# A change to a kernel

A Trainium2 kernel in raw Bass. Each change is traced through the code before it is run; then its result is given, and at the end why.

## The inputs

From the reference program:

~~~python
D_MODEL = 1024
BATCH = 1
SEQ = 512
DEPTH = 2
N_MIXERS = 2
N_HGRN_LAYERS = (DEPTH + 1) // 2
N_DSA_LAYERS = DEPTH // 2
HGRN_EXPAND = 128
HGRN_HEADS = D_MODEL // HGRN_EXPAND
HGRN_DK = HGRN_EXPAND
HGRN_DV = D_MODEL // HGRN_HEADS
HGRN_CHUNK = 32
ATT_HEADS = 16
ATT_HEAD_DIM = D_MODEL // ATT_HEADS
ATT_KV_HEADS = 2
ATT_GROUP = ATT_HEADS // ATT_KV_HEADS
IDX_HEADS = 8
IDX_HEAD_DIM = 64
TOPK_MAX = 256
Q_BLOCK = 128
DSA_SPLITS = (ATT_HEADS * ATT_HEAD_DIM, ATT_KV_HEADS * ATT_HEAD_DIM, ATT_KV_HEADS * ATT_HEAD_DIM,
              IDX_HEADS * IDX_HEAD_DIM, IDX_HEAD_DIM, IDX_HEADS)
DSA_IN_WIDTH = sum(DSA_SPLITS)
REL_BUCKETS = 32
REL_MAX_DIST = 128
D_FF = 2816
CONV_WIDTH = 3
EPS = 1e-6
NEG_BIG = -1e30
TINY = 1e-30
N_MIXERS_2 = 3
GRID_W = 64
N_HEADS = 16
HEAD_DIM = D_MODEL // N_HEADS
N_KV_HEADS = 4
ROPE_THETA = 10000.0
HY_ORDER = 2
HY_EMB_DIM = 33
HY_FILTER_WIDTH = 64
HY_FAST_DECAY = 0.3
HY_SLOW_DECAY = 1.5
HY_TARGET = 1e-2
S5_GROUP = 16
def setup_inputs(seed=0):
    out = dict(first_inputs(seed))
    for name, value in second_inputs(seed + 1).items():
        if name != "x":
            out[name + "_2"] = value
    return out
def setup_inputs(seed=0):
    import zlib
    import numpy as np
    out = dict(_drawn_inputs(seed))
    spreads = {}
    factors = {'rel_bias': 4.501,
     'ffn_conv_b': 3.834,
     'norm1_g_2': 4.652,
     'norm2_g_2': 6.547,
     'final_g_2': 2.957,
     'attn_q_gain_2': 8.0,
     'attn_k_gain_2': 8.0,
     'hy_conv_b_2': 4.749,
     'hy_f_b1_2': 4.105,
     'hy_f_b2_2': 3.017,
     'hy_f_freq_2': 8.0,
     'ffn_conv_b_2': 8.0}
    for name, (base, spread) in spreads.items():
        noise = np.random.default_rng([zlib.crc32(name.encode()), seed]).standard_normal(out[name].shape)
        drawn = base * np.exp(spread * noise) if base else spread * noise
        out[name] = __import__('jax').numpy.asarray(drawn.astype(out[name].dtype))
    for name, factor in factors.items():
        out[name] = (out[name] * factor).astype(out[name].dtype)
    return out
~~~

## The kernel

This version passes the check below. Parts that the changes do not touch are left out, as marked.

~~~python
import math
from contextlib import ExitStack
import numpy as np
import concourse.bass as bass
from concourse import mybir
F = mybir.dt.float32
R = mybir.dt.float32r
ALU = mybir.AluOpType
ACTF = mybir.ActivationFunctionType
AX_X = mybir.AxisListType.X
MUL, ADD, SUB = ALU.mult, ALU.add, ALU.subtract
L = 512
D = 1024
NT = D // 128
DFF = 2816
CW = 2048
NRAW, NW = 3, 3
# ... lines 18 to 24 left out
GROUPS = ((0, 4), (4, 8), (8, 11))
# ... lines 26 to 62 left out
    at = 0
# ... lines 64 to 73 left out
def shape_constants():
# ... lines 75 to 87 left out
    large = 16 + (np.log(nf / f32(16)) / f32(math.log(8.0)) * f32(16)).astype(np.int32)
    bucket = np.where(dist < 16, dist, np.minimum(large, 31))
    c["onehot"] = (np.arange(32)[:, None] == bucket[None, :]).astype(f32)
    n_freq = 16
    inv = (f32(1.0) / (f32(10000.0) ** (np.arange(n_freq, dtype=f32) / f32(n_freq)))).astype(f32)
    pos = np.arange(L)
    ang = np.concatenate([(pos // 64).astype(f32)[:, None] * inv, (pos % 64).astype(f32)[:, None] * inv], axis=1)
    pair = (np.arange(128) % 64) // 2
    c["cos"] = np.cos(ang).astype(f32)[:, pair].T
    c["sin"] = np.sin(ang).astype(f32)[:, pair].T
    g = np.arange(128) // 64
    c["pairs"] = (g[:, None] == np.arange(2)[None, :]).astype(f32)
    perm = np.zeros((128, 128), f32)
    i = np.arange(0, 128, 2)
# ... lines 102 to 108 stand in the diff
    a2 = (w[:, None] * fr[None, :]).astype(f32)
    z = np.concatenate([tl[:, None], np.cos(a2), -np.sin(a2)], axis=1).astype(f32)
    c["zT"] = z[order].T
    deltas = np.abs(np.linspace(math.log(1e-2) / 1.5, math.log(1e-2) / 0.3, D, dtype=f32))
# ... lines 113 to 122 stand in the diff
    return {k: np.ascontiguousarray(v, dtype=f32) for k, v in c.items()}
class Nothing:
    def then_inc(self, sem, by):
        return self
def nothing(*a, **k):
    return Nothing()
class Eng:
    def __init__(self, e):
        self.e, self.seen = e, {}
    def wait_ge(self, sem, value):
        if self.e is not None and self.seen.get(sem, 0) < value:
            self.seen[sem] = value
            self.e.wait_ge(sem, value)
    @property
    def matmul(self):
        return self.e.matmul if self.e else nothing
# ... lines 139 to 145 left out
    def copy(self):
        return self.e.copy if self.e else nothing
# ... lines 148 to 151 left out
    def tensor_tensor(self):
        return self.e.tensor_tensor if self.e else nothing
    @property
    def tensor_scalar(self):
        return self.e.tensor_scalar if self.e else nothing
# ... lines 157 to 187 left out
    def mark(self, name, *events, by=1):
        self.total[name] = self.total.get(name, 0) + by
        for event in events:
            self.value[event] = (name, self.total[name])
        self.newest[name.split("_")[0]] = (name, self.total[name])
        return (self.handles[name] if self.handles else None), by
    def end(self, engine, stage):
        self.value["end", stage, engine] = self.newest[engine]
    def at(self, *event):
        if self.counted is None:
            return None, 0
        name, value = self.counted[event]
        return self.handles[name], value
def stream_plan(A):
    items = []
    def cols(w, c0, n, k0=0, k1=None):
# ... lines 204 to 206 left out
        placed, at = [], 0
# ... lines 208 to 270 left out
def build(nc, A, out):
    ctx = ExitStack()
    with ctx:
# ... lines 274 to 277 left out
        banks8 = ctx.enter_context(nc.psum_tensor("ps", [128, 8, 512], F))
        ps = [banks8[:, b, :] for b in range(8)]
# ... lines 280 to 282 left out
        ident, ones = sb([128, 128]), sb([128, 128])
# ... lines 284 to 294 left out
        hhf, hlf = sb([128, NT, L]), sb([128, NT, L])
        whf, wlf = ([sb([128, CW]) for _ in range(NW)] for _ in range(2))
# ... lines 297 to 306 left out
        with ExitStack() as st:
            H = Memory()
# ... lines 309 to 372 left out
        fw, iv = items["hy", "fw"], items["hy", "iv"]
        fwm, ivm = (raw[it["r"]][:, :].rearrange("p (k n) -> p k n", n=1024) for it in (fw, iv))
        keep, hold = iv["i"] % NW, (fw["i"] + 2) % NW
        Y.a1, Y.aT, Y.w3 = rb[0][0:64, :], rb[0], rb[1]
        Y.zt = Y.F2[0:33, 0:L]
        Y.Yt = acc4
        Y.y = [t[hold][:, :].rearrange("p (f q c) -> p f q c", f=2, q=4) for t in (whf, wlf)]
        Y.abs = Y.F2[:, :].rearrange("p (w t c) -> p w t c", w=2, t=4)
        Y.sizes = Y.abs[:, 0]
        Y.KK = wlf[keep][:, :].rearrange("p (f q c) -> p f q c", f=2, q=4)
        Y.XX = whf[keep][:, 0:1024].rearrange("p (q c) -> p q c", q=4)
        Y.A4s = [whf[keep][:, 1024:2048].rearrange("p (q c) -> p q c", q=4), Y.A4b[:, :].rearrange("p (q c) -> p q c", q=4)]
        Y.sdz = [t[:, 0:6, :].rearrange("p a l -> p (a l)").rearrange("p (w t c) -> p w t c", w=3, t=4) for t in (hhf, hlf)]
# ... lines 386 to 391 stand in the diff
            return ((4, 5), (6, 7) if name == "KK" and i == 0 else (0, 1))[ft]
        def token_bank(i, half):
# ... lines 394 to 399 stand in the diff
            if n in (0, 1):
                wt = lambda tap, tile: v("cw0", 132 * n + 44 * tap + tile)
                bias = lambda tile: v("cb0", 44 * n + tile)
                return (wt, bias), (lambda tap, tile: wt(tap, AF + tile), lambda tile: bias(AF + tile)), 2
            m = n - 2
            return (lambda tap, tile: v("cw1", 66 * m + 22 * tap + tile), lambda tile: v("cb1", 22 * m + tile)), None, 1
        def taps(dst, src, offset):
            found = []
            for tap in range(3):
                sh = tap - offset
                if sh < 0:
                    found.append((tap, dst[:, -sh:L], src[:, 0:L + sh]))
                elif sh > 0:
                    found.append((tap, dst[:, 0:L - sh], src[:, sh:L]))
            return found
        def alternate(t, n, first, second, step=1):
# ... lines 416 to 425 left out
        mark, at = signals.mark, signals.at
        def pe_program(pe):
            mark, at, end = signals.mark, signals.at, signals.end
            freed = [None] * 8
            def wait_bank(b):
                for event in freed[b] or ():
                    pe.wait_ge(*at(*event))
# ... lines 433 to 445 left out
            def project(sem, key, banks, done, then, tile=None, ready=None, rows=None, cols=(0, 1)):
# ... lines 447 to 454 left out
                for k in rows:
                    for event in ready(k):
                        pe.wait_ge(*at(*event))
                    for j in cols:
                        bk = banks[j]
                        c = slice(128 * j, 128 * j + 128)
                        last = k == it["kt"] - 1
                        m = product(ps[bk][:, :], [((a[:, k, c], b[:, k, c]), tile(k))], k == 0, last)
                        if last:
                            m.then_inc(*mark(sem, done[j], *([("used", key)] if j == 1 else [])))
                            freed[bk] = then[j]
            def project_half(key, j, half, bank, rows, ready, tile=None):
# ... lines 467 to 472 left out
                for k in rows:
                    for event in ready(k):
                        pe.wait_ge(*at(*event))
# ... lines 476 to 478 left out
            def project_tokens(key, c0, n, o, tt, ready):
# ... lines 480 to 482 left out
                for k in range(NT):
                    for event in ready(k):
                        pe.wait_ge(*at(*event))
# ... lines 486 to 513 left out
            def halved_end(sem, r, key, banks, ready, tile, squared):
                kt = items[key]["kt"]
                stage, i = NEXT[r]
                for j in range(2):
                    b = banks[1][j]
                    wait_bank(b)
                    project_half(key, j, 0, b, range(kt), ready, tile).then_inc(*mark(sem, ("res", r, 6 + j, 0)))
# ... lines 521 to 560 left out
            def last_end(sem, key, banks, ready, tile):
                kt = items[key]["kt"]
# ... lines 563 to 608 left out
                                m.then_inc(*mark(sem, done[n][j], *([("used", key)] if j == len(own) - 1 else [])))
# ... lines 610 to 790 left out
            def ffn(n):
# ... lines 792 to 813 left out
                def down(gi):
                    q0, q1 = GROUPS[gi]
                    t0 = 2 * q0
                    last = gi == len(GROUPS) - 1
# ... lines 818 to 976 left out
            def attention():
# ... lines 978 to 1021 left out
                for tt in range(4):
# ... lines 1023 to 1027 left out
                    if c0:
                        m.then_inc(*mark("pe_attn", ("av_mm", half), *([("used", ("attn", "v"))] if half else [])))
# ... lines 1030 to 1052 left out
            def hyena():
                ready = lambda k: [("h", "hy", k, "hi"), ("h", "hy", k, "lo")]
                def filters(i):
                    pe.wait_ge(*at("negated", i))
                    pe.wait_ge(*at("delayed"))
                    for lt in range(4):
                        b = filter_bank(i, lt)
                        wait_bank(b)
                        pe.matmul(ps[b][:, :], Y.aT[:, 128 * lt:128 * lt + 128], Y.w3[:, :], start=True, stop=True).then_inc(
                            *mark("pe_hy", ("filter_mm", i, lt)))
                        freed[b] = [("filter", i, lt)]
                def filter_norm(i):
                    b = norm_bank(i)
                    pe.wait_ge(*at("sizes", i))
                    wait_bank(b)
                    for ct in range(2):
                        for lt in range(2):
# ... lines 1070 to 1089 stand in the diff
                        b = token_bank(i, half)
                        wait_bank(b)
                        for t in range(2):
                            for ct in range(2):
# ... lines 1094 to 1100 stand in the diff
                    pe.wait_ge(*at("raw", ("hy", "iv")))
                    for ft in range(2):
                        pe.wait_ge(*at("folded", i, ft))
                        for ct in range(2):
                            b = 6 + ct
                            cs = slice(128 * ct, 128 * ct + 128)
                            wait_bank(b)
                            for half, (qc, qs) in enumerate(((0, 3), (2, 1))):
# ... lines 1109 to 1112 left out
                            if ft == 1:
                                m.then_inc(*mark("pe_hy", ("out_mm", i, ct), *([("used", ("hy", "iv"))] if i == 7 and ct == 1 else [])))
# ... lines 1115 to 1117 left out
                for c in range(2, 12):
                    project("pe_hy", ("hy", "in", c), ((2, 3), (0, 1))[c % 2], [("u_mm", 2 * c + i) for i in range(2)],
                            [[("u", 2 * c + i)] for i in range(2)], ready=ready)
                    if c in (3, 6):
# ... lines 1122 to 1126 left out
                        else:
                            pe.wait_ge(*at("sine", 0))
                            pe.wait_ge(*at("w2"))
                            m = pe.matmul(ps[4][:, :], Y.w2[:, :], Y.a1, start=True, stop=True)
                        m.then_inc(*mark("pe_hy", ("a_mm", c // 6)))
                        freed[4] = [("a_read", c // 6)]
                    elif c == 7:
                        filters(0)
                    elif c == 9:
# ... lines 1136 to 1156 stand in the diff
                residual("pe_hy", 14, [("hy", "out", j) for j in range(4)], ((2, 3), (4, 5)),
                         lambda k: [("h", "hy_o", k, "hi"), ("h", "hy_o", k, "lo")], amid=(4, lambda: invert(7)))
                end("pe", "hy")
            begin()
            end("pe", "begin")
# ... lines 1162 to 1171 left out
        def act_program(act):
# ... lines 1173 to 1176 left out
            def split(number):
# ... lines 1178 to 1184 left out
                elif it["before"] is not None:
                    act.wait_ge(*at("used", by_number[it["before"]]["key"]))
# ... lines 1187 to 1189 left out
            def rms(dst, bank, n, done, name):
                act.wait_ge(*at(*done))
                act.activation(dst, ps[bank][:, 0:dst.shape[1]], ACTF.Sqrt, bias=eps[:, 0:1], scale=1024.0 / n).then_inc(
# ... lines 1193 to 1234 left out
            def squares(r, j, gain):
                if j == 4:
                    act.activation(warm[:, :], eps[:, :], ACTF.Sqrt).then_inc(*mark("act_stat"))
                for i in ((0, 1) if gain else (0,)):
                    g = v("final_norm", j) if i else 1.0
                    act.wait_ge(*at("x", r, j))
                    dst = (ht if i else sq)[1 if j in (0, 5, 7) else 0]
# ... lines 1242 to 1247 left out
                    act.activation(dst[:, :], x[:, j, :], ACTF.Square, scale=g).then_inc(*mark("act_sq", ("sq", r, i, j)))
# ... lines 1249 to 1294 left out
            def hgrn():
# ... lines 1296 to 1343 left out
                def collect(h, n):
# ... lines 1345 to 1355 left out
                    dst, src = (H.SO[:, 0:512], slice(0, 512)) if n == 8 else (H.SO[:, 512:768], slice(0, 256))
# ... lines 1357 to 1481 left out
            def dsa(before):
# ... lines 1483 to 1491 left out
                act.activation(S.ident[:, :], ident[:, :], ACTF.Copy).then_inc(*mark("act_dsa", ("ident_r",)))
                act.wait_ge(*at("ki_mm"))
                act.copy(S.ki[0:64, :], ps[2][0:64, :]).then_inc(*mark("act_dsa", ("ki",)))
                act.copy(S.relu[0][64:72, :], ps[2][64:72, :]).then_inc(*mark("act_dsa", ("wi_row",)))
                for i in range(2):
                    act.wait_ge(*at("qi_mm", i))
                    act.copy(S.qi[:, i, :], ps[i][:, :]).then_inc(*mark("act_dsa", ("qi", i)))
# ... lines 1499 to 1501 left out
                for n in range(24):
                    if n == 12:
                        for i in range(2):
                            act.wait_ge(*at("qi_mm", 2 + i))
                            act.copy(S.qi[:, 2 + i, :], ps[(3, 7)[i]][:, :]).then_inc(*mark("act_dsa", ("qi", 2 + i)))
# ... lines 1507 to 1514 left out
                act.copy(S.k2[:, 0, :], ps[0][:, :]).then_inc(*mark("act_dsa", ("dk",)))
                act.wait_ge(*at("vt_mm"))
                act.copy(S.P[0][:, :], ps[1][:, :]).then_inc(*mark("act_dsa", ("vt",)))
# ... lines 1518 to 1522 left out
                for c in range(4):
# ... lines 1524 to 1527 left out
                    if c == 0:
                        act.wait_ge(*at("v_turned"))
                        act.copy(S.V[:, :, :].rearrange("p a b -> p (a b)"), ps[7][:, :]).then_inc(*mark("act_dsa", ("dv",)))
# ... lines 1531 to 1550 left out
            def attention(before):
# ... lines 1552 to 1570 left out
                for half in range(2):
                    act.wait_ge(*at("av_mm", half))
                    act.copy(T.V[:, 2 * half:2 * half + 2, :].rearrange("p a b -> p (a b)"), ps[2 + half][:, :]).then_inc(*mark("act_attn", ("av", half)))
# ... lines 1574 to 1589 left out
            def hyena(before):
                fence(before)
                def filter_sizes(i):
                    act.wait_ge(*at("filter", i, 3))
                    if i:
                        act.wait_ge(*at("norm_mm", i - 1))
                        m = act.activation(Y.abs[:, :], Y.sdz[i % 2][:, 0:2], ACTF.Abs)
                    else:
# ... lines 1598 to 1610 stand in the diff
                        if i >= 3:
                            act.wait_ge(*at("XX_mm", i - 2, 1, 1))
                        else:
                            act.wait_ge(*at("used", ("hy", "in", 11 if i else 9)))
                        src = ps[token_bank(i, half)][:, :].rearrange("p (t c) -> p t c", t=2)
                        act.copy(sdz(i, 2)[:, 2 * half:2 * half + 2], src).then_inc(*mark("act_hy", ("z", i, half)))
                def skip(i):
                    o, cq = divmod(i, 4)
                    for ct in range(2):
                        j = 2 * cq + ct
                        act.wait_ge(*at("u_out", j) if o else at("u", j))
                        if i:
                            act.wait_ge(*at("uo", i - 1, ct))
                        act.activation(Y.tv[ct][:, :], Y.u[:, j, :], ACTF.Copy, scale=v("skip", 8 * o + j)).then_inc(*mark("act_hy", ("skip", i, ct)))
                def high(j):
                    act.wait_ge(*at("uo", 4 + j // 2, j % 2))
                    act.wait_ge(*at("XX_mm", 6, 1, 1))
                    act.activation(hh[:, j, :], Y.u[:, j, :], ACTF.Copy).then_inc(*mark("act_h", ("h", "hy_o", j, "hi")))
                for c in range(12):
                    for i in range(2):
                        t, b = 2 * c + i, ((2, 3), (0, 1))[c % 2][i]
                        act.wait_ge(*at("u_mm", t))
                        act.activation(Y.u[:, t, :], ps[b][:, :], ACTF.Identity, bias=v("hy_cb", t), scale=v("hy_cw", 24 + t)).then_inc(
                            *mark("act_hy", ("u_0", t)))
                    if c in (3, 6):
                        act.wait_ge(*at("angle", c // 6))
                        n = (64, 128)[c // 6]
                        act.activation(rb[0][0:n, :], Y.F2[0:n, 1024:1024 + L], ACTF.Sin).then_inc(*mark("act_hy", ("sine", c // 6)))
                    if c < 9:
                        ahead(("hy", "in", c))
                    if c == 8:
                        filter_sizes(0)
# ... lines 1643 to 1659 stand in the diff
                        split(items["hy", "out", 0]["i"])
                    elif i == 6:
                        for j in range(4):
                            high(j)
                for j in range(4, 8):
                    high(j)
# ... lines 1666 to 1690 left out
        def dve_program(dve):
# ... lines 1692 to 1695 left out
            def step(*name):
                return mark("dve_step", name)
            def split_low(number):
# ... lines 1699 to 1703 left out
                dve.tensor_tensor(wl[w][:, 0:n], raw[it["r"]][:, 0:n], wh[w][:, 0:n].bitcast(F), SUB).then_inc(*mark("dve_lo", ("lo", it["key"])))
# ... lines 1705 to 1708 left out
            def low(dst, src, high, sem, name):
                dve.wait_ge(*at(*name, "hi"))
                dve.tensor_tensor(dst, src, high.bitcast(F), SUB).then_inc(*mark(sem, (*name, "lo")))
# ... lines 1712 to 1780 left out
            def modulated(r, layer, gain, first, then):
                stage, base = NEXT[r][0], 48 * layer + 8 * first
                dve.wait_ge(*at("mod", 2 if layer else 1, ADA[2 if layer else 1][2] - 1))
                dve.tensor_scalar(g1c[:, :], mod[:, base + 8:base + 16], 1.0, None, ADD).then_inc(*step("g1", stage, 0))
                dve.wait_ge(*at("g1", stage, 0))
                dve.tensor_tensor(g1c[:, :], g1c[:, :], v(gain, 8 * layer, 8), MUL).then_inc(*step("g1", stage, 1))
                dve.wait_ge(*at("g1", stage, 1))
                normalise_halves(r, lambda j: g1c[:, j:j + 1], base, then)
            def accumulate(r, j, gain):
                for i in ((0, 1) if gain else (0,)):
                    one, total = ht if i else sq
# ... lines 1792 to 1856 left out
            def hgrn():
# ... lines 1858 to 1877 left out
                def level(h, n):
# ... lines 1879 to 1889 left out
                    if n < 8:
                        dve.wait_ge(*at("level", h, n))
                        both = alternate(H.XP[i], n, 0, L + bl)
# ... lines 1893 to 1947 left out
            def ffn(n, before):
# ... lines 1949 to 1953 left out
                def conv(cv, tile, b, dst, name):
                    dve.wait_ge(*at(name + "_0", n, tile))
                    found = taps(dst, ps[b], offset)
                    for k, (tap, o, i) in enumerate(found):
                        last = k == len(found) - 1
# ... lines 1959 to 2103 left out
            def end_and_modulated():
# ... lines 2105 to 2110 left out
                one, two = (rb[i][:, 0:128] for i in range(2))
# ... lines 2112 to 2114 left out
                dve.tensor_tensor(two, one, ps[OTHER][:, 0:128], MUL).then_inc(*step("mean", "half"))
                dve.wait_ge(*at("mean", "half"))
                dve.tensor_tensor(two, two, one, MUL).then_inc(*mark("dve_stat", ("mean", "attn")))
                dve.wait_ge(*at("rms", "attn"))
                dve.reciprocal(two, two).then_inc(*step("second"))
                dve.wait_ge(*at("second"))
                dve.scalar_tensor_tensor(two, two, 32.0, one, MUL, MUL).then_inc(*mark("dve_stat", ("inverse", "attn")))
# ... lines 2122 to 2126 left out
            def attention(before):
                fence(before)
                waiting = dict(middle=[], end=[])
                def rotate_middle(n):
# ... lines 2131 to 2134 left out
                    else:
# ... lines 2136 to 2138 left out
                        dve.tensor_scalar(nr, r, -4.0, None, MUL).then_inc(*step("minus", n))
# ... lines 2140 to 2147 left out
                    dve.tensor_tensor(T.t2[i][:, :], ps[b2][:, :], T.sin[:, :], MUL).then_inc(*mark("dve_attn", ("rot_sin", n)))
                    dve.tensor_tensor(T.qg[i][:, :], T.qg[i][:, :], T.cos[:, :], MUL).then_inc(*mark("dve_attn", ("rot_cos", n)))
                    dve.wait_ge(*at("rot_cos", n))
                    if n < 2:
                        dve.tensor_tensor(T.t2[i][:, :], T.t2[i][:, :], T.qg[i][:, :], ADD).then_inc(*mark("dve_attn", ("rot_t", n)))
                    else:
                        dve.tensor_tensor(T.q[:, n - 2, :], T.t2[i][:, :], T.qg[i][:, :], ADD).then_inc(*mark("dve_attn", ("rot_t", n), ("rot", n)))
# ... lines 2155 to 2198 left out
            def hyena(before):
# ... lines 2200 to 2204 left out
                def sine(n, bias):
# ... lines 2206 to 2208 left out
                    dve.tensor_scalar(t, ps[4][0:rows, :], bias, v("freq")[0:rows], ADD, MUL).then_inc(*mark("dve_hy", ("a_read", n)))
                    dve.wait_ge(*at("a_read", n))
                    dve.tensor_scalar(k, t, 1.0 / (2 * math.pi), MAGIC, MUL, ADD).then_inc(*step("turns", n, 0))
                    dve.wait_ge(*at("turns", n, 0))
                    dve.tensor_scalar(k, k, -MAGIC, None, ADD).then_inc(*step("turns", n, 1))
                    for c, cst in enumerate((C1, C2, C3)):
                        dve.wait_ge(*at("turns", n, c + 1))
                        dve.scalar_tensor_tensor(t, k, -cst, t, MUL, ADD).then_inc(*step("turns", n, c + 2))
                    dve.wait_ge(*at("turns", n, 4))
                    dve.tensor_scalar(t, t, 3.1415925, -3.1415925, ALU.min, ALU.max).then_inc(*mark("dve_hy", ("angle", n)))
                def filters(i):
                    if i == 0:
                        dve.wait_ge(*at("sine", 1))
                    elif i < 3:
                        dve.wait_ge(*at("used", ("hy", "in", 11)))
# ... lines 2224 to 2226 left out
                    for lt in range(4):
                        b = filter_bank(i, lt)
                        dve.wait_ge(*at("filter_mm", i, lt))
                        if i:
                            m = dve.tensor_tensor(Y.sdz[i % 2][:, 0:2, lt, :], ps[b][:, :].rearrange("p (w c) -> p w c", w=2),
                                                  Y.dec[:, lt:lt + 1, :].broadcast_to([128, 2, 256]), MUL)
                        else:
                            dve.tensor_tensor(sdz(0, 0)[:, lt, :], ps[b][:, 0:256], Y.dec[:, lt, :], MUL).then_inc(*step("filter", 0, lt))
                            m = dve.tensor_tensor(sdz(0, 1)[:, lt, :], ps[b][:, 256:512], Y.dec[:, lt, :], MUL)
                        m.then_inc(*mark("dve_hy", ("filter", i, lt)))
# ... lines 2237 to 2244 stand in the diff
                    dve.reciprocal(Y.inv[:, c], ps[norm_bank(i)][:, 0:2]).then_inc(*mark("dve_hy", ("norm", i)))
# ... lines 2246 to 2263 stand in the diff
                        b, j, t = 6 + ct, 2 * cq + ct, Y.tv[ct]
                        tw = t[:, :].rearrange("p (t two) -> p two t", two=2)
                        dve.wait_ge(*at("skip", i, ct))
                        dve.wait_ge(*at("out_mm", i, ct))
                        dve.wait_ge(*at("inverse_norm", i))
                        c = 2 * (i % 4) + ct
# ... lines 2270 to 2279 stand in the diff
                    Xv, Av = (t.rearrange("p (f w) c -> p f w c", w=2) for t in (XX, A4))
                    kc, ks = (Kv[:, :, w:w + 1, :].broadcast_to([128, 2, 2, 256]) for w in range(2))
                    dve.wait_ge(*at("XX", i, ft, "all"))
                    dve.wait_ge(*at("KK", i, ft, "all"))
                    if i:
                        dve.wait_ge(*at("yt_sin", i - 1, ft))
                    dve.tensor_tensor(Av, Xv, kc, MUL).then_inc(*mark("dve_hy", ("product_c", i, ft)))
                    dve.wait_ge(*at("product_c", i, ft))
                    dve.tensor_tensor(Xv, Xv, ks, MUL).then_inc(*mark("dve_hy", ("product_s", i, ft)))
# ... lines 2289 to 2291 left out
                    dve.tensor_tensor(Y.Yv[:, 0], Av[:, :, 0, :], Xv[:, :, 1, :], SUB).then_inc(*mark("dve_hy", ("yt_cos", i, ft)))
                    dve.tensor_tensor(Y.Yv[:, 1], Av[:, :, 1, :], Xv[:, :, 0, :], ADD).then_inc(*mark("dve_hy", ("yt_sin", i, ft)))
                def folded(i, ft):
# ... lines 2295 to 2298 left out
                    dve.tensor_tensor(UV[:, 0], Y.Yv[:, :, 0, :], Y.Yv[:, :, 1, :], ADD).then_inc(*mark("dve_hy", ("uv", i, ft, 0)))
                    dve.tensor_tensor(UV[:, 1], Y.Yv[:, :, 0, :], Y.Yv[:, :, 1, :], SUB).then_inc(*mark("dve_hy", ("folded", i, ft)))
                for c in range(12):
                    for i in range(2):
                        t, b = 2 * c + i, ((2, 3), (0, 1))[c % 2][i]
                        dve.wait_ge(*at("u_0", t))
                        dve.scalar_tensor_tensor(Y.u[:, t, 1:L], ps[b][:, 0:L - 1], v("hy_cw", t), Y.u[:, t, 1:L], MUL, ADD).then_inc(
                            *mark("dve_hy", ("u_1", t)))
                        dve.wait_ge(*at("u_1", t))
                        dve.scalar_tensor_tensor(Y.u[:, t, 0:L - 1], ps[b][:, 1:L], v("hy_cw", 48 + t), Y.u[:, t, 0:L - 1], MUL, ADD).then_inc(
# ... lines 2309 to 2319 left out
                    elif c == 10:
                        dve.wait_ge(*at("used", ("hy", "in", 10)))
                        for ft in range(2):
                            transform("KK", 0, ft, Y.KK[:, ft])
                dve.wait_ge(*at("used", ("hy", "in", 11)))
# ... lines 2325 to 2376 left out
        def pool_program(pool):
# ... lines 2378 to 2381 left out
            def low(dst, src, high, sem, name):
                pool.wait_ge(*at(*name, "hi"))
                pool.tensor_tensor(dst, src, high.bitcast(F), SUB).then_inc(*mark(sem, (*name, "lo")))
            def low_weight(key):
# ... lines 2386 to 2388 left out
                pool.tensor_tensor(wl[w][:, 0:n], raw[it["r"]][:, 0:n], wh[w][:, 0:n].bitcast(F), SUB).then_inc(*mark("pool_lo", ("lo", it["key"])))
# ... lines 2390 to 2425 left out
                end("pool", "dsa")
            def attention():
                scale("attn", T)
                end("pool", "attn")
            def hyena(before):
# ... lines 2431 to 2439 stand in the diff
            hgrn()
            ffn(0, "hgrn")
            dsa()
            ffn(1, "dsa")
            attention()
# ... lines 2445 to 2447 left out
        def sp_program(sp):
# ... lines 2449 to 2452 left out
            def load(name, dst, src):
                sp.dma_start(dst, src).then_inc(*mark(f"ld_{name}", (name,), by=16))
            def weight(number):
# ... lines 2456 to 2458 left out
                if it["special"]:
                    for event in it["raw_free"]:
                        sp.wait_ge(*at(*event))
# ... lines 2462 to 2506 left out
            w3 = items["hy", "out", 0]["i"]
            sp.wait_ge(*at("spread", "hy", 1))
            for i in range(8):
                o, cq = divmod(i, 4)
                if i:
                    sp.wait_ge(*at("filter_mm", i - 1, 3))
                for d_ in range(2):
                    for twice in range(2):
                        c = 2048 * o + 1024 * d_ + 256 * cq
                        sp.dma_start(Y.w3[64 * d_:64 * d_ + 64, 256 * twice:256 * twice + 256], A["hy_f_w3_2"][0][:, c:c + 256]).then_inc(
# ... lines 2517 to 2519 left out
                sp.dma_start(Y.dec[:, :, :], A["c_decay"][:, :, 256 * cq:256 * cq + 256]).then_inc(*mark("ld_dec", ("dec", i), by=16))
# ... lines 2521 to 2590 left out
~~~

## The check

Each version is built for the chip and then run in the instruction-level simulator with its race detector on. The run must end, and the outputs must be finite and agree with the reference within bounds. A version can fail by a data race, a semaphore race, a deadlock, NaN or inf, wrong values, a read of memory that it has not written, or a refusal by the build. The simulator fills memory that was never written with NaN and refuses most reads of bytes that still belong to an earlier tile. The race detector takes semaphore waits and drains, with what follows from them, as order. Queue order serves between TensorE's matmuls and transposes, except in the row-tile case below; on another engine it does not order a compute instruction's write after an earlier compute instruction's read, whatever the distance. It also counts as data races, when nothing orders them, two engines on one PSUM bank and 32-partition quadrant, reads included; two matmuls from different row tiles of one tiling mode into one bank and quadrant; and two Pool instructions in which different Q7 cores both read or both write the same 16 partitions, the cores being counted from each operand's start partition. A wait on an engine's compute instruction covers its earlier compute instructions. Most reads of SBUF or PSUM bytes last written under another tensor's name are refused, padding included.

## Change 1, to the kernel above

~~~diff
--- before.py
+++ after.py
@@ -102,7 +102,7 @@
     perm[i + 1, i] = -1.0
     perm[i, i + 1] = 1.0
     c["perm"] = perm
-    order = np.concatenate([np.arange(0, L, 2), np.arange(1, L, 2)])
+    order = np.concatenate([np.arange(r, L, 4) for r in (0, 2, 1, 3)])
     tl = np.linspace(0.0, 1.0, L, dtype=f32)
     w = (f32(2.0 * math.pi) * np.arange(L, dtype=f32) / f32(L)).astype(f32)
     fr = np.linspace(1e-4, 15, 16, dtype=f32)
@@ -113,10 +113,15 @@
     decay = np.exp(-tl[:, None] * deltas[None, :]).astype(f32)
     c["decay"] = decay[order].reshape(4, 128, D).transpose(1, 0, 2)
     om = 2 * np.pi * (np.arange(256) + 0.5) / 1024
+    fw = np.zeros((256, 1024))
+    for lt, r in enumerate((0, 2, 1, 3)):
+        phase = np.outer(np.arange(r, L, 4), om[0:128])
+        fw[0:128, 256 * lt:256 * lt + 128], fw[0:128, 256 * lt + 128:256 * lt + 256] = np.cos(phase), np.sin(phase)
+    mirrored = np.outer(np.arange(3, L, 4), om[255:127:-1])
+    fw[128:256, 0:128], fw[128:256, 128:256] = np.cos(mirrored), np.sin(mirrored)
+    c["fw"] = fw.astype(f32)
+    om = np.concatenate([om[0:128], om[255:127:-1]])
     ev, od = np.arange(0, L, 2), np.arange(1, L, 2)
-    fw = np.concatenate([np.cos(np.outer(ev, om)), np.cos(np.outer(od, om)),
-                         np.sin(np.outer(ev, om)), np.sin(np.outer(od, om))], axis=1)
-    c["fw"] = fw.astype(f32)
     iv = np.concatenate([np.cos(np.outer(om, ev)), np.cos(np.outer(om, od)),
                          np.sin(np.outer(om, ev)), np.sin(np.outer(om, od))], axis=1)
     c["iv"] = iv.astype(f32)
@@ -386,6 +391,8 @@
         Y.first = [t.rearrange("p (t c) -> p t c", t=4) for t in (Y.A4b[:, :], acc4[:, :], whf[fw["i"] % NW][:, 0:1024])]
         Y.Yv = Y.Yt[:, :].rearrange("p (w f c) -> p w f c", w=2, f=2)
         Y.ef, Y.tv = [sq[0], sq[1]], [ht[0], ht[1]]
+        Y.even = {"XX": hhf[:, 6:8, :], "KK": hlf[:, 6:8, :]}
+        Y.even_first = whf[keep][:, 0:1024].rearrange("p (a l) -> p a l", a=2)
         def filter_bank(i, lt):
             return ((6, 7, 2, 3) if i else (4, 5, 6, 7))[lt]
         def transform_banks(name, i, ft):
@@ -394,6 +401,8 @@
             return (2 if i else 6) + half
         def norm_bank(i):
             return 2 if i else 4
+        def even_parts(name, i):
+            return Y.even[name] if name == "XX" or i else Y.even_first
         def sdz(i, w):
             return Y.sdz[i % 2][:, w] if i else Y.first[w]
         def conv_weights(n):
@@ -1070,20 +1079,30 @@
                             m = pe.matmul(ps[b][:, ct:ct + 1], Y.sizes[:, lt, 128 * ct:128 * ct + 128], ones[:, 0:1], start=lt == 0, stop=lt == 1)
                     m.then_inc(*mark("pe_hy", ("norm_mm", i)))
                     freed[b] = [("norm", i)]
-                def transform(name, i, ft, srcs):
+                def transform(name, i, srcs):
                     pe.wait_ge(*at("raw", ("hy", "fw")))
-                    for half, b in enumerate(transform_banks(name, i, ft)):
+                    direct, other = (lambda lt, sine: fwm[:, 0, 256 * lt + 128 * sine:256 * lt + 128 * sine + 128]), lambda sine: fwm[:, 1, 128 * sine:128 * sine + 128]
+                    for t in range(2):
+                        b = transform_banks(name, i, t)[0]
                         wait_bank(b)
-                        for q, sc in ((half, srcs[0]), (2 + half, srcs[1])):
-                            cols = slice(256 * q + 128 * ft, 256 * q + 128 * ft + 128)
-                            o = ps[b][:, 0:256] if q < 2 else ps[b][:, 256:512]
-                            for kt in range(2):
-                                m = pe.matmul(o, fwm[:, kt, cols], sdz(i, sc)[:, 2 * half + kt, :], start=kt == 0, stop=kt == 1)
-                        m.then_inc(*mark("pe_hy", (name + "_mm", i, ft, half)))
-                        freed[b] = [(name, i, ft, "even" if half == 0 else "all")]
-                def filter_transform(i, ft):
+                        for sine in range(2):
+                            m = pe.matmul(ps[b][:, 256 * sine:256 * sine + 256], direct(t, sine), sdz(i, srcs[sine])[:, t, :], start=True, stop=True)
+                        m.then_inc(*mark("pe_hy", (name + "_mm", i, t, 0)))
+                        freed[b] = [(name, i, t, "even")]
+                    for ft in range(2):
+                        b = transform_banks(name, i, ft)[1]
+                        wait_bank(b)
+                        for sine in range(2):
+                            one = direct(2, 1 - sine) if ft else direct(2, sine)
+                            three = other(sine) if ft else direct(3, sine)
+                            o = ps[b][:, 256 * sine:256 * sine + 256]
+                            pe.matmul(o, one, sdz(i, srcs[sine])[:, 2, :], start=True, stop=False)
+                            m = pe.matmul(o, three, sdz(i, srcs[sine])[:, 3, :], start=False, stop=True)
+                        m.then_inc(*mark("pe_hy", (name + "_mm", i, ft, 1)))
+                        freed[b] = [(name, i, ft, "all")]
+                def filter_transform(i):
                     pe.wait_ge(*at("filter", i, 3))
-                    transform("KK", i, ft, (0, 1))
+                    transform("KK", i, (0, 1))
                 def tokens(i):
                     cq = i % 4
                     for half in range(2):
@@ -1094,7 +1113,7 @@
                                 j = 2 * cq + ct
                                 pe.wait_ge(*at("u_out", j) if i >= 4 else at("u", j))
                                 m = pe.transpose(ps[b][:, 256 * t + 128 * ct:256 * t + 128 * ct + 128],
-                                                 Y.u[:, j, half + 256 * t:256 * t + 256:2], ident[:, :])
+                                                 Y.u[:, j, half + 2 * t:L:4], ident[:, :])
                         m.then_inc(*mark("pe_hy", ("z_mm", i, half)))
                         freed[b] = [("z", i, half)]
                 def invert(i):
@@ -1136,21 +1155,18 @@
                         filter_norm(0)
                         tokens(0)
                     elif c == 10:
-                        for ft in range(2):
-                            filter_transform(0, ft)
+                        filter_transform(0)
                 filters(1)
                 for i in range(8):
                     for half in range(2):
                         pe.wait_ge(*at("z", i, half))
-                    for ft in range(2):
-                        transform("XX", i, ft, (2, 2))
+                    transform("XX", i, (2, 2))
                     if i < 7:
                         filter_norm(i + 1)
                     if i:
                         invert(i - 1)
                     if i < 7:
-                        for ft in range(2):
-                            filter_transform(i + 1, ft)
+                        filter_transform(i + 1)
                         tokens(i + 1)
                     if i + 2 < 8:
                         filters(i + 2)
@@ -1598,13 +1614,14 @@
                         act.activation(Y.abs[:, 0], sdz(0, 0), ACTF.Abs).then_inc(*mark("act_hy", ("abs_s", 0)))
                         m = act.activation(Y.abs[:, 1], sdz(0, 1), ACTF.Abs)
                     m.then_inc(*mark("act_hy", ("abs", i)))
-                last_all = [None, None]
-                def transform(name, i, ft):
-                    act.wait_ge(*at(name + "_mm", i, ft, 0))
-                    if last_all[ft]:
-                        act.wait_ge(*at(*last_all[ft]))
-                    act.copy(Y.ef[ft][:, :], ps[transform_banks(name, i, ft)[0]][:, :]).then_inc(*mark("act_hy", (name, i, ft, "even")))
-                    last_all[ft] = (name, i, ft, "all")
+                last_parts = [None]
+                def transform(name, i):
+                    for t in range(2):
+                        act.wait_ge(*at(name + "_mm", i, t, 0))
+                        if t == 0 and last_parts[0]:
+                            act.wait_ge(*at(*last_parts[0]))
+                        act.copy(Y.ef[t][:, :], ps[transform_banks(name, i, t)[0]][:, :]).then_inc(*mark("act_hy", (name, i, t, "even")))
+                    last_parts[0] = ("difference", name, i)
                 def tokens(i):
                     for half in range(2):
                         act.wait_ge(*at("z_mm", i, half))
@@ -1643,17 +1660,14 @@
                     elif c == 9:
                         tokens(0)
                     elif c == 10:
-                        for ft in range(2):
-                            transform("KK", 0, ft)
+                        transform("KK", 0)
                 for i in range(8):
-                    transform("XX", i, 0)
+                    transform("XX", i)
                     if i < 7:
                         filter_sizes(i + 1)
-                    transform("XX", i, 1)
                     skip(i)
                     if i < 7:
-                        for ft in range(2):
-                            transform("KK", i + 1, ft)
+                        transform("KK", i + 1)
                         tokens(i + 1)
                     if i == 5:
                         act.wait_ge(*at("XX_mm", 0, 1, 1))
@@ -2237,8 +2251,6 @@
                 def sizes(i):
                     dve.wait_ge(*at("abs", i))
                     dve.tensor_tensor(Y.sizes, Y.abs[:, 0], Y.abs[:, 1], ALU.max).then_inc(*mark("dve_hy", ("sizes_0", i)))
-                    dve.wait_ge(*at("sizes_0", i))
-                    dve.tensor_tensor(Y.sizes[:, 0:2], Y.sizes[:, 0:2], Y.sizes[:, 2:4], ADD).then_inc(*mark("dve_hy", ("sizes", i)))
                 def filter_norm(i):
                     c = slice(2 * (i % 4), 2 * (i % 4) + 2)
                     dve.wait_ge(*at("norm_mm", i))
@@ -2246,18 +2258,25 @@
                     dve.wait_ge(*at("norm", i))
                     dve.tensor_scalar(Y.inv[:, c], Y.inv[:, c], 2.0 ** -9, None, MUL).then_inc(*mark("dve_hy", ("inverse_norm", i)))
                 def transform(name, i, ft, dst):
-                    bB = transform_banks(name, i, ft)[1]
-                    e = Y.ef[ft]
-                    dve.wait_ge(*at(name, i, ft, "even"))
+                    odd = ps[transform_banks(name, i, ft)[1]]
+                    e = even_parts(name, i)[:, ft, :]
+                    dve.wait_ge(*at("difference" if ft else "sum", name, i))
                     dve.wait_ge(*at(name + "_mm", i, ft, 1))
                     if name == "KK":
                         if i:
                             dve.wait_ge(*at("product_s", i - 1, ft))
                     elif ft or i:
                         dve.wait_ge(*at("yt_sin", i if ft else i - 1, 0 if ft else 1))
-                    dve.tensor_tensor(dst[:, 0:2, :].rearrange("p a c -> p (a c)"), e[:, :], ps[bB][:, :], ADD).then_inc(*step(name, "sum", i, ft))
-                    dve.tensor_tensor(dst[:, 2, :], e[:, 0:256], ps[bB][:, 0:256], SUB).then_inc(*step(name, "cos", i, ft))
-                    dve.tensor_tensor(dst[:, 3, :], ps[bB][:, 256:512], e[:, 256:512], SUB).then_inc(*mark("dve_hy", (name, i, ft, "all")))
+                    both = lambda t: t.rearrange("p (a c) -> p a c", a=2)
+                    if ft:
+                        dve.tensor_tensor(dst[:, 0:4:3, :], both(e), both(odd[:, :]), ADD).then_inc(*step(name, "sum", i, ft))
+                        dve.tensor_tensor(dst[:, 2, :], e[:, 0:256], odd[:, 0:256], SUB).then_inc(*step(name, "cos", i, ft))
+                        m = dve.tensor_tensor(dst[:, 1, :], odd[:, 256:512], e[:, 256:512], SUB)
+                    else:
+                        dve.tensor_tensor(dst[:, 0:2, :], both(e), both(odd[:, :]), ADD).then_inc(*step(name, "sum", i, ft))
+                        dve.tensor_tensor(dst[:, 2, :], e[:, 0:256], odd[:, 0:256], SUB).then_inc(*step(name, "cos", i, ft))
+                        m = dve.tensor_tensor(dst[:, 3, :], odd[:, 256:512], e[:, 256:512], SUB)
+                    m.then_inc(*mark("dve_hy", (name, i, ft, "all")))
                 def invert(i):
                     o, cq = divmod(i, 4)
                     for ct in range(2):
@@ -2270,10 +2289,10 @@
                         dve.scalar_tensor_tensor(tw, ps[b][:, :].rearrange("p (two t) -> p two t", two=2), Y.inv[:, c:c + 1], tw, MUL, ADD).then_inc(
                             *mark("dve_hy", ("conv_read", i, ct)))
                         dve.wait_ge(*at("conv_read", i, ct))
-                        g = 8 * (o + 1) + j
-                        dve.wait_ge(*at("u", g))
-                        dve.tensor_tensor(Y.u[:, j, :], t[:, :], Y.u[:, g, :], MUL).then_inc(
-                            *mark("dve_hy", ("uo", i, ct), *([("u_out", j)] if o == 0 else [])))
+                        if i == 7:
+                            g = 8 * (o + 1) + j
+                            dve.wait_ge(*at("u", g))
+                            dve.tensor_tensor(Y.u[:, j, :], t[:, :], Y.u[:, g, :], MUL).then_inc(*mark("dve_hy", ("uo", i, ct)))
                 def products(i, ft):
                     A4, XX = Y.A4s[ft], Y.XX
                     Kv = Y.KK[:, ft].rearrange("p (f w) c -> p f w c", w=2)
@@ -2431,9 +2450,56 @@
                 fence(before)
                 pool.wait_ge(*at("sine", 1))
                 pool.memset(Y.aT[64:128, 0:1], 0.0).then_inc(*mark("pool_hy", ("delayed",)))
+                last = [("delayed",)]
+                def behind(*event):
+                    pool.wait_ge(*at(*last[0]))
+                    last[0] = event
+                def negated(i):
+                    pool.wait_ge(*at("w3", i))
+                    behind("negated", i)
+                    pool.tensor_scalar(Y.w3[64:128, 256:512], Y.w3[64:128, 256:512], -1.0, None, MUL).then_inc(*mark("pool_hy", ("negated", i)))
+                def sizes(i):
+                    pool.wait_ge(*at("sizes_0", i))
+                    behind("sizes", i)
+                    pool.tensor_tensor(Y.sizes[:, 0:2], Y.sizes[:, 0:2], Y.sizes[:, 2:4], ADD).then_inc(*mark("pool_hy", ("sizes", i)))
+                def transform(name, i):
+                    e = even_parts(name, i)
+                    for t in range(2):
+                        pool.wait_ge(*at(name, i, t, "even"))
+                    if name == "KK" and i == 0:
+                        pool.wait_ge(*at("used", ("hy", "in", 10)))
+                    elif i == 0 or (name == "KK" and i == 1):
+                        pool.wait_ge(*at("used", ("hy", "in", 11)))
+                    else:
+                        for ft in range(2):
+                            pool.wait_ge(*at(name, i - 1, ft, "all"))
+                    behind("sum", name, i)
+                    pool.tensor_tensor(e[:, 0, :], Y.ef[0][:, :], Y.ef[1][:, :], ADD).then_inc(*mark("pool_hy", ("sum", name, i)))
+                    behind("difference", name, i)
+                    pool.tensor_tensor(e[:, 1, :], Y.ef[0][:, :], Y.ef[1][:, :], SUB).then_inc(*mark("pool_hy", ("difference", name, i)))
+                def gated(i):
+                    o, cq = divmod(i, 4)
+                    for ct in range(2):
+                        j = 2 * cq + ct
+                        g = 8 * (o + 1) + j
+                        pool.wait_ge(*at("conv_read", i, ct))
+                        pool.wait_ge(*at("u", g))
+                        behind("uo", i, ct)
+                        pool.tensor_tensor(Y.u[:, j, :], Y.tv[ct][:, :], Y.u[:, g, :], MUL).then_inc(
+                            *mark("pool_hy", ("uo", i, ct), *([("u_out", j)] if o == 0 else [])))
+                negated(0)
+                sizes(0)
+                transform("KK", 0)
+                negated(1)
                 for i in range(8):
-                    pool.wait_ge(*at("w3", i))
-                    pool.tensor_scalar(Y.w3[64:128, 256:512], Y.w3[64:128, 256:512], -1.0, None, MUL).then_inc(*mark("pool_hy", ("negated", i)))
+                    transform("XX", i)
+                    if i < 7:
+                        sizes(i + 1)
+                        transform("KK", i + 1)
+                    if i:
+                        gated(i - 1)
+                    if i + 2 < 8:
+                        negated(i + 2)
                 end("pool", "hy")
             begin()
             end("pool", "begin")
~~~

### Trace

1. The diff, hunk by hunk.
- `order`: four residue runs (0, 2, 1, 3) mod 4 instead of even/odd; it feeds `zT` and `decay`.
- `fw` is rebuilt as [256, 1024] with direct cos/sin per residue in k=0 and mirrored residue 3 in k=1; `om` is reordered for `iv`.
- `Y.even` (`hhf`/`hlf` slices 6:8), `Y.even_first` (`whf[keep]`), `even_parts`.
- PE `transform` covers both ft in one call and takes half of the cosine/sine work from symmetry; banks stay 4 to 7 and 0, 1.
- PE `tokens` transposes `half + 2 * t:L:4`.
- PE callers.
- ACT `transform` copies two even banks into `Y.ef`, waiting for a Pool event; ACT callers become `transform`, `filter_sizes`, `skip`, `transform`.
- DVE: `sizes` loses its add, `transform` reads Pool's result, and `invert` gates only at i=7.
- Pool gains `sizes`, `transform` and `gated` on `pool_hy`.

2. Token and filter order. Tile index 2*half+t takes start half+2t: tiles 0..3 start at 0, 2, 1, 3, the same as `order`. The column cleared by `Y.aT[64:128, 0:1]` is still time 0. Consistent.

3. Is the transform algebra right? For ft=1, `om[255:127:-1]` gives w' = pi/2 - w.
- At t=4m, cos is unchanged and sin is negated. At t=4m+2, cos is negated and sin is kept. So the difference of tiles 0 and 1 holds the even cosine part and minus the even sine part.
- DVE for ft=1 writes `dst[:, 0:4:3, :]` = e + odd. Quarter 0 is the cosine sum, and quarter 3 is odd sine minus true even sine. Quarter 1 is `odd - e`, the true sine sum; quarter 2 is the cosine difference. These match the ft=0 meanings.
- At t=4m+1, cos(w't)=sin(wt), hence `direct(2, 1 - sine)`. Residue 3 uses `other(sine)`, the mirrored table.
- `iv` takes the same reordered `om`, so its rows match the new ft=1 bins. Values agree.

4. Is `Y.even_first` overwritten too early? It has the bytes of `Y.XX`. KK 0 is written by Pool after `used` of in 10, the wait DVE uses before writing the `keep` slot of `wlf`. DVE reads it in KK 0 and later writes XX 0 after `XX_mm`(0,0,1). Before that matmul PE ran `filters(1)`, whose lt=1 bank is 7, freed by ("KK",0,1,"all"). DVE's wait on the matmul therefore follows the last read of `even_first`. Closed.

5. Are the `hhf[:, 6:8]` and `hlf[:, 6:8]` areas free? The first writes (XX 0, KK 1) wait for `used` of in 11. Later ones wait for both "all" events of i-1, that is, for DVE's reads. `high(6)` and `high(7)` wait for `uo` of 7, a DVE event behind the last XX reads. No race here.

6. `Y.ef`: ACT's t=0 copy waits for `last_parts[0]`, the previous ("difference", name, i), which is Pool's last read of both halves. ACT's and Pool's transforms run in one sequence: KK 0, XX 0, KK 1, XX 1. Ordered.

7. Sizes. Pool waits `sizes_0` and marks `sizes`; PE's `filter_norm` waits `sizes`. The next overwrite of `Y.abs` waits `norm_mm` of i-1. Ordered.

8. Gating: who marks `uo`? DVE only under `if i == 7`; for 0 to 6 only Pool's `gated`, which waits `conv_read`. That event follows `skip` and `out_mm`, so the older reads of `Y.u[:, j, :]` by ACT and PE are done. As data ordering it holds.

9. Operand legality. Pool touches only SBUF (`Y.ef`, `Y.even`, `Y.even_first`, `Y.u`, `Y.tv`, `Y.sizes`, `Y.w3`, `Y.aT`); the Trainium skill's PSUM page forbids GpSimd there, and no new Pool operand is in PSUM. Each DVE tensor_tensor takes one PSUM input and one SBUF input. The odd pair accumulates with `start=True` then `start=False`, and the sine pair into the other columns starts after the cosine pair has finished, so clearing the bank's bits loses nothing.

10. Now the cross-engine order of the waits. First trip, ACT i=0: `transform("XX", 0)`, `filter_sizes(1)`, `skip(0)` (`if i:` is false, so no `uo` wait), `transform("KK", 1)`, `tokens(1)`. Pool i=0: XX 0, `sizes(1)`, KK 1, no `gated`, `negated(2)`. Pool's KK 1 waits on ACT's KK 1 copies, and ACT reaches them. PE's XX 0, `filter_norm(1)`, KK 1 mm can proceed. Trip 0 ends.

11. Trip i=1. ACT: `transform("XX", 1)`, `filter_sizes(2)`, then `skip(1)`, which runs `act.wait_ge(*at("uo", i - 1, ct))`, that is ("uo", 0, 0). Only after it come `transform("KK", 2)` and its marks ("KK", 2, 0, "even") and ("KK", 2, 1, "even").
Pool: `transform("XX", 1)`, `sizes(2)`, `transform("KK", 2)`, and only then `if i: gated(i - 1)`, which marks ("uo", 0, ct). Pool's `transform("KK", 2)` begins with `pool.wait_ge(*at(name, i, t, "even"))`.
So ACT waits for `uo` of 0 before making KK 2 even, and Pool waits for KK 2 even before making `uo` of 0.

12. Can anything break the cycle? `Eng.wait_ge` drops a wait only if the same semaphore was already awaited to that value. ACT's highest `pool_hy` wait so far is at most ("difference","KK",1), plus the earlier events that counts. The value for ("uo",0,0) lies above the counts of the sum and difference of KK 2, since Pool marks in program order. DVE no longer marks `uo` for 0; its `invert` does so under `if i == 7`. The ACT mark `even` for KK 2 occurs once. PE's KK 2 product is irrelevant, since ACT never reaches its copy. Each engine's stream is in order, so neither wait can be passed by a later instruction.

13. Was this cycle absent before? Formerly DVE's `invert(0)` made `uo` right behind `conv_read`, which needs `skip(0)`, `out_mm` and `inverse_norm`. None of these needs ACT's KK 2. Moving the gate to Pool behind KK(i+1) adds the dependence. DVE's main loop is in lines left out, but it enters no edge of the cycle.

14. Remaining places: `negated(i + 2)` also stands behind the blocked Pool stream, so PE's `filters(3)` would stop as well; later trips repeat the same pattern. No race was found in the printed lines up to trip 1.

15. Weighing: the algebra, the reused buffers and the operands hold. The circular wait between ACT's `skip(1)` and Pool's `transform("KK", 2)` is certain on every schedule, and no other fault was found ahead of it. The forecast is that the run stops in the hyena loop at i=1, with ACT, Pool and then the others waiting for ever.

Verdict before the run: it deadlocks (chance of passing: 3 in 100).

### Result

The version deadlocked.

~~~text
DeadlockException: Deadlock detected!
simulate(): machine quiescent with 17 timeline(s) still parked — deadlock:
  core 0 I-21516: parked on SemWait { wait: SyncWait { sync_type: semaphore, id: 158, ant_name: Some("pool_hy"), wait_mode: sem_ge_imm, wait_value: Some(20), wait_reg: None }, receive_overhead_ns: 12 }
  core 0 I-3419: parked on SemWait { wait: SyncWait { sync_type: semaphore, id: 158, ant_name: Some("pool_hy"), wait_mode: sem_ge_imm, wait_value: Some(18), wait_reg: None }, receive_overhead_ns: 8 }
  core 0 I-606: parked on SemWait { wait: SyncWait { sync_type: semaphore, id: 108, ant_name: Some("pe_hy"), wait_mode: sem_ge_imm, wait_value: Some(73), wait_reg: None }, receive_overhead_ns: 0 }
[cut]
~~~

## Trying a fix

Step 11 found it. Recounting `pool_hy` gives 18 to ("uo", 0, 0), behind the sum and difference of KK 2 at 16 and 17; 20 is `negated(3)`. The cut message names no waiting engines. Pool must gate between `sizes(i + 1)` and `transform("KK", i + 1)`.

~~~diff
--- before.py
+++ after.py
@@ -2496,7 +2496,8 @@
                     if i < 7:
                         sizes(i + 1)
-                        transform("KK", i + 1)
                     if i:
                         gated(i - 1)
+                    if i < 7:
+                        transform("KK", i + 1)
                     if i + 2 < 8:
                         negated(i + 2)
~~~

`gated(i - 1)` needs `conv_read`, which needs PE's `invert(i - 1)` and so `sizes(i + 1)`, already issued by Pool. It needs no KK i+1. The old ACT order forced DVE to invert before KK i+1, so the left-out DVE loop likely suits. Counts are recomputed and no buffer moves. The remaining risk is a race or a wrong value in later trips, which the deadlock would have hidden. Chance of passing: 86 in 100.

The patched version passed the check.

The pass confirms the swap and, in the simulator only, the guess that the left-out DVE loop suits it; the patched version was not run on a chip. It cures the fault and keeps the whole change. It adds no order: KK i+1's copies already follow `skip(i)`, which waits for `uo` of i-1. The try's "Pool must gate between" is too strong: moving ACT's `skip(i)` behind `transform("KK", i + 1)` also breaks the cycle.

## Why change 1 failed

The rule is in the code: an engine runs its stream in order, so a wait that can be met only by something behind it, through another engine, never ends. In the passing kernel DVE's `invert` marked `uo` right after `conv_read`, which protected the same ACT order. A chip would hang too: the Trainium skill's page on debugging hangs lists an unsatisfiable set of semaphore waits as a cause.

The trace in hindsight. The forecast was right. Step 11 decided it, with step 12 showing that `Eng.wait_ge` cannot drop the wait. Step 1's "half of the cosine/sine work" is loose: one transform over both ft goes from 16 matmuls to 12, as the even tiles take 4 instead of 8 and the odd tiles still take 8. Step 9's "Each DVE tensor_tensor takes one PSUM input and one SBUF input" holds for those of DVE's `transform` but not for all: the maximum in `sizes` and the gate at `i == 7` read two SBUF tensors, which is legal too. The patched version supports the closures of steps 2 to 9 on values, reused buffers and operands in the simulator, as it keeps those lines. Step 13 left DVE's main loop aside as not printed; the cycle does not need it.

To carry over. When a mark moves to another engine's stream, list what stands ahead of it there and check that none of those waits needs an instruction that the waiting engine issues after its wait on that mark; run the first trip in which the guarded wait is active.
